# A change to a kernel

A Trainium2 kernel in raw Bass. Each change is traced through the code before it is run; then its result is given, and at the end why.

## The inputs

From the reference program:

~~~python
D_MODEL = 1024
BATCH = 1
SEQ = 512
DEPTH = 1
CTX_LEN = 256
GRID_W = 64
HEAD_DIM = 128
N_Q_HEADS = D_MODEL // HEAD_DIM
N_KV_HEADS = N_Q_HEADS // 4
GQA_GROUP = N_Q_HEADS // N_KV_HEADS
ROPE_AXIS_DIM = HEAD_DIM // 2
ROPE_THETA = 10000.0
Q_BLOCK = 128
CONV_DIM = D_MODEL
CONV_WIDTH = 31
PEER_HEADS = 8
PEER_N_KEYS = 128
PEER_EXPERTS = PEER_N_KEYS * PEER_N_KEYS
PEER_TOPK = 16
PEER_KEY_DIM = 256
PEER_HALF = PEER_KEY_DIM // 2
PEER_CHUNK = 128
N_MOD = 6
EPS = 1e-6
Q_W = N_Q_HEADS * HEAD_DIM
KV_W = N_KV_HEADS * HEAD_DIM
IN_SPLITS = (Q_W, Q_W + KV_W, Q_W + 2 * KV_W, Q_W + 2 * KV_W + 2 * CONV_DIM, Q_W + 2 * KV_W + 2 * CONV_DIM + D_MODEL)
IN_W = IN_SPLITS[-1] + D_MODEL
DEPTH_2 = 2
CHUNK = 64
CONV_CH = 512
CONV_WIDTH_2 = 3
GLA_HEADS = 4
GLA_DK = 64
GLA_DV = 128
GLA_KW = GLA_HEADS * GLA_DK
GLA_VW = GLA_HEADS * GLA_DV
GATE_RANK = 16
GATE_NORMALIZER = 16.0
GATE_LOG_MIN = -1.0
MIX_WIDTH = CONV_CH + GLA_VW
D_FF = 2816
N_EXPERTS = 8
TOP_K = 2
def setup_inputs(seed=0):
    out = dict(first_inputs(seed))
    for name, value in second_inputs(seed + 1).items():
        if name != "x":
            out[name + "_2"] = value
    return out
def setup_inputs(seed=0):
    import zlib
    import numpy as np
    out = dict(_drawn_inputs(seed))
    spreads = {}
    factors = {'ctx': 3.351,
     'b_mod': 2.731,
     'q_norm_g': 8.0,
     'k_norm_g': 8.0,
     'conv_b': 7.305,
     'conv_ln_b': 8.0,
     'gk_b_2': 8.0,
     'gla_norm_w_2': 8.0}
    for name, (base, spread) in spreads.items():
        noise = np.random.default_rng([zlib.crc32(name.encode()), seed]).standard_normal(out[name].shape)
        drawn = base * np.exp(spread * noise) if base else spread * noise
        out[name] = __import__('jax').numpy.asarray(drawn.astype(out[name].dtype))
    for name, factor in factors.items():
        out[name] = (out[name] * factor).astype(out[name].dtype)
    return out
~~~

## The kernel

This version passes the check below. Parts that the changes do not touch are left out, as marked.

~~~python
from contextlib import ExitStack, contextmanager
import numpy as np
import concourse.bass as bass
from concourse import mybir
F32 = mybir.dt.float32
U32 = mybir.dt.uint32
I32 = mybir.dt.int32
F32R = mybir.dt.float32r
ACT = mybir.ActivationFunctionType
ALU = mybir.AluOpType
AX = mybir.AxisListType
ds = bass.ds
P = 128
D = 1024
KT = D // P
T = 512
# ... lines 17 to 25 left out
PH, PTOP, PKEYS = 8, 16, 128
# ... lines 27 to 32 left out
FF = 2816
FT = FF // P
NE = 8
# ... lines 36 to 40 left out
BLOCKS = (TOP2 * T) // P + NE - 1
DOUBLES = 4
SINGLES = BLOCKS - 2 * DOUBLES
FC = 2 * P
STEPS = FF // FC
HALF_FT = FT // 2
LOW = -3.0e38
ROWS = 20
# ... lines 49 to 55 left out
MOE_ORDER = [(0, 0), (1, 0)] + [x for c in range(1, STEPS) for x in ((0, c), (1, c), (2, c - 1))] + [(2, STEPS - 1)]
MOE_SLABS = len(MOE_ORDER)
ROUNDED = 3
# ... lines 59 to 63 left out
    at = 0
    for name, width in (
        ("b_mod", NMOD), ("norm1", KT), ("norm2", KT), ("final", KT), ("qk_gain", HEADS + KV_HEADS),
        ("k_gain", 1), ("conv_w", KT * TAPS), ("conv_b", KT), ("cln_g", KT), ("cln_b", KT),
        ("ada_b", 2 * NMOD), ("ln1_g", 2 * KT), ("ln1_b", 2 * KT), ("ln2_g", 2 * KT), ("ln2_b", 2 * KT),
        ("gk_b", 2 * 2), ("gla_g", 2), ("conv2_w", 2 * CONV2 * TAPS2), ("conds", 2 * KT),
    ):
# ... lines 71 to 76 left out
    at = 0
    for name, width in (("ident", P), ("ones", P), ("perm", P), ("causal", P), ("before", P),
                        ("pair", 2 * P), ("iota", P), ("cos", T), ("sin", T), ("carry", T), ("half", 2)):
# ... lines 80 to 85 left out
        self.sem, self.base = sem, 0
    def at(self, n):
        return self.base + n
    def close(self, n):
        self.base += n
# ... lines 91 to 97 left out
class Program:
# ... lines 99 to 103 left out
        self.used = 0
# ... lines 105 to 108 left out
    def sig(self, name):
        if name not in self.signals:
            self.signals[name] = Signal(self.ctx.enter_context(self.nc.semaphore(name)))
        return self.signals[name]
    def vec(self, name, i=0, n=1):
        at, _ = VECTORS[name]
        return self.vectors[:, ds(at + i, n)]
    def const(self, name, rows=P, a=0, b=None):
        at, w = CONSTS[name]
# ... lines 118 to 168 left out
    def take(self, eng, first, n, out_of_bank, width=SLOTS):
# ... lines 170 to 184 left out
    def round_slab(self, act, s, base, i):
# ... lines 186 to 192 left out
        act.activation(s.high[:, i % 2, :], self.ring[(base + i) % SLOTS][:, 0:D], ACT.Copy).then_inc(rounded.sem, 1)
    def split_slabs(self, pool, s, base, n):
        rounded, split = self.sig("slab_rounded"), self.sig("slab_split")
        for i in range(n):
            high, low = s.third if i == 2 and s.third is not None else (s.high[:, i % 2, :], s.low[:, i % 2, :])
            pool.wait_ge(rounded.sem, rounded.at(i + 1))
            pool.tensor_tensor(low, self.ring[(base + i) % SLOTS][:, 0:D], high.bitcast(F32), ALU.subtract).then_inc(split.sem, 1)
    def round_source(self, act, s, src):
        rounded = self.sig("h_rounded")
        for k in range(KT):
            act.activation(s.hhigh[:, k, :], src[:, k, :], ACT.Copy).then_inc(rounded.sem, 1)
# ... lines 204 to 232 left out
    def normalise(self, src, width, eps, outs, centre=False, also=None, averages=True):
# ... lines 234 to 240 left out
        with nc.Block() as block:
# ... lines 242 to 244 left out
            def _(act):
# ... lines 246 to 251 left out
                for k in range(KT):
                    act.wait_ge(scaled.sem, scaled.at(k + 1))
                    for n, (dst, func, scale, bias) in enumerate(outs):
# ... lines 255 to 258 left out
                        if bias is None:
                            act.activation(dst[:, k, 0:width], at, ACT.Copy, scale=scale(k)).then_inc(normed.sem, 1)
# ... lines 261 to 332 left out
    def spin(self, pe, n, at=None):
# ... lines 334 to 346 left out
        at = slice(k * P, (k + 1) * P)
# ... lines 348 to 352 left out
    def fine_pair(self, pe, s):
        split = self.sig("slab_split")
        pe.wait_ge(self.taken, self.used - SLOTS + 2)
# ... lines 356 to 358 left out
    def fine_rest(self, pe, s):
        for j in range(2, SLOTS):
            pe.wait_ge(self.taken, self.used + j - SLOTS + 1)
            self.fine(pe, s, ready=None, halves=s.third if j == 2 else None)(j, j).then_inc(self.slab_used, 1)
# ... lines 363 to 374 left out
        at = s.mring[n % ROW_SLOTS]
# ... lines 376 to 387 left out
        at = layer * NMOD
        self.add_bias(dve, self.mod2[:, at:at + NMOD], self.vec("ada_b", at, NMOD), NMOD)
        for n, part in enumerate((1, 2, 4, 5)):
# ... lines 391 to 395 left out
    def begin(self, s):
        nc, d, sig = self.nc, self.d, self.sig
# ... lines 398 to 413 left out
        def scalar(act):
# ... lines 415 to 424 left out
            act.activation(s.conds[:], self.vec("conds", 0, 2 * KT), ACT.Silu).then_inc(ready.sem, 1)
            act.wait_ge(conded.sem, conded.at(16))
            act.activation(self.crow[:], self.crow[:], ACT.Silu).then_inc(awake.sem, 1)
# ... lines 428 to 499 left out
        def close():
            for signal, n in ((squared, 2 * KT), (summed, 2), (rooted, 2), (inverted, 2), (scaled, 2 * KT), (normed, KT), (context, KT),
                              (cooked, 2), (ready, 1), (conded, 16), (awake, 3)):
                signal.close(n)
            for signal in rows:
                signal.close(16)
        return scalar, tensor, vector, close
    def project(self, s):
        nc = self.nc
        free, tapped, kept = self.sig("gate_slot_free"), self.sig("tapped"), self.sig("conv_kept")
# ... lines 510 to 516 left out
        with nc.Block() as block:
# ... lines 518 to 542 left out
            def _(pool):
                rounded, split = self.sig("slab_rounded"), self.sig("slab_split")
                def add(c):
                    pool.wait_ge(kept.sem, kept.at(c + 1))
# ... lines 547 to 558 left out
            def _(act):
                def kv(i):
# ... lines 561 to 563 left out
                    if i < 2:
                        act.activation(s.kc[:, i, :], self.side[:, i, 0:CTX], ACT.Copy)
                        act.activation(s.qk[:, HEADS + i, :], bank, ACT.Copy).then_inc(self.taken, 1)
                    else:
                        g = slice((i - 2) * P, (i - 1) * P)
                        act.activation(s.v[:, TT:ST, g], self.side[:, i, 0:CTX].rearrange("p (a c) -> p a c", c=P), ACT.Copy)
                        act.activation(s.v[:, 0:TT, g], bank.rearrange("p (a c) -> p a c", c=P), ACT.Copy).then_inc(self.taken, 1)
                def keep(c):
                    act.wait_ge(tapped.sem, tapped.at(TAPS * (c + 1)))
                    act.activation(s.conv[:, c, :], self.side[:, c % 2, :], ACT.Copy).then_inc(kept.sem, 1)
# ... lines 574 to 582 left out
                for i in range(N):
# ... lines 584 to 588 left out
                    if part < 2:
                        if part == 0:
                            act.wait_ge(free.sem, free.at(c + 1))
                        act.activation(s.ab[:, 2 * (c % 2) + part, :], bank, ACT.Copy if part else ACT.Sigmoid).then_inc(self.taken, 1)
                    elif other < HEADS:
                        act.activation(s.qk[:, other, :], bank, ACT.Copy).then_inc(self.taken, 1)
# ... lines 595 to 601 left out
            def _(dve):
# ... lines 603 to 606 left out
                for c in range(KT):
# ... lines 608 to 612 left out
                    if c >= 2:
                        dve.wait_ge(kept.sem, kept.at(c - 1))
# ... lines 615 to 628 left out
    def conv_out(self, s, gain, bias):
# ... lines 630 to 635 left out
        with self.nc.Block() as block:
# ... lines 637 to 655 left out
            def _(act):
# ... lines 657 to 663 left out
                for k in range(KT):
                    act.wait_ge(scaled.sem, scaled.at(k + 1))
                    act.activation(self.h[:, k, :], s.conv[:, k, :], ACT.Silu, scale=gain(k), bias=bias(k)).then_inc(normed.sem, 1)
                act.wait_ge(second.sem, second.at(32))
                act.activation(self.crow[:], self.crow[:], ACT.Silu).then_inc(self.sig("cond_ready").sem, 1)
# ... lines 669 to 690 left out
        for signal in (centred, squared, scaled, normed):
# ... lines 692 to 699 left out
    def attend(self, s):
        sig = self.sig
        squared, summed, rooted, inverted = sig("h_squared"), sig("h_summed"), sig("h_rooted"), sig("h_inverted")
        tabled, turned, products, rotated = sig("q_staged"), sig("h_turned"), sig("h_products"), sig("h_rotated")
# ... lines 704 to 707 left out
        weighted, kept = sig("weighted"), sig("kept")
# ... lines 709 to 722 left out
        def flips(half):
            return self.side[:, half, :].rearrange("p (a n) -> p a n", n=P)
        with self.nc.Block() as block:
# ... lines 726 to 730 left out
            def _(pe):
                def turn(i):
                    unit, out = turns[i]
                    if i >= EARLY:
                        pe.wait_ge(rotated.sem, rotated.at(i - 2))
                    pe.matmul(out, s.turn[:, 0 if unit < HEADS else 1, :], s.qk[:, unit, :], start=True, stop=True).then_inc(turned.sem, 1)
# ... lines 737 to 753 left out
                def weigh(head):
# ... lines 755 to 757 left out
                    if head:
                        pe.wait_ge(kept.sem, kept.at(head))
# ... lines 760 to 762 left out
                def column_sums(first, n, into):
                    for i in range(first, first + n):
                        unit, column = order[i]
# ... lines 766 to 797 left out
            def _(act):
                for j, unit in enumerate((0, HEADS)):
                    act.activation(s.turn[:, j, :], self.const("perm"), ACT.Copy, scale=self.vec("qk_gain", unit)).then_inc(tabled.sem, 1)
                for i, (unit, column) in enumerate(order):
                    act.activation(s.sq[i], unit, ACT.Square).then_inc(squared.sem, 1)
# ... lines 803 to 805 left out
                for c in range(KEYS):
                    act.activation(s.diag[:, c, :], self.const("ident"), ACT.Copy, scale=s.inv[:, c:c + 1]).then_inc(lined.sem, 1)
# ... lines 808 to 815 left out
                def move(n):
# ... lines 817 to 820 left out
                    act.activation(s.pt[:, head % 2, 0:4, tile * P:(tile + 1) * P], flips(0), ACT.Copy).then_inc(moved_a.sem, 1)
                def keep(head):
                    act.wait_ge(weighted.sem, weighted.at(head + 1))
                    act.activation(s.o[:, head, :], self.side[:, 2, :], ACT.Copy).then_inc(kept.sem, 1)
# ... lines 825 to 834 left out
            def _(dve):
                def rotate(i, part):
                    unit, out = turns[i]
                    at = s.qk[:, unit, :]
                    if part == 0:
                        dve.tensor_tensor(s.cosx[:, i % 2, :], at, s.cos[:, 0 if unit < HEADS else 1, :], ALU.mult).then_inc(products.sem, 1)
                        dve.wait_ge(turned.sem, turned.at(i + 1))
                        dve.tensor_tensor(s.sinx[:, i % 2, :], out, self.const("sin"), ALU.mult).then_inc(products.sem, 1)
                    else:
                        dve.wait_ge(products.sem, products.at(2 * i + 2))
                        if i < EARLY:
                            dve.wait_ge(squared.sem, squared.at(i + 2 if unit < HEADS else i + 1))
# ... lines 847 to 863 left out
                def move(n):
# ... lines 865 to 868 left out
                    dve.tensor_copy(s.pt[:, head % 2, 4:ST, tile * P:(tile + 1) * P], flips(1)[:, 0:ST - 4, :]).then_inc(moved_b.sem, 1)
                for j, unit in enumerate((HEADS, 0)):
                    dve.tensor_scalar(s.cos[:, 1 - j, :], self.const("cos"), self.vec("qk_gain", unit), None, ALU.mult).then_inc(ranked.sem, 1)
# ... lines 872 to 907 left out
        for signal in (scored, topped, biased, powered, inverse, probable, flipped, moved_a, moved_b):
# ... lines 909 to 989 left out
    def flip_tiles(self, src, dst, to_natural, after=None, ahead=False):
# ... lines 991 to 995 left out
        with self.nc.Block() as block:
# ... lines 997 to 1013 left out
            def _(dve):
                for i in range(n):
                    t, k0 = where(i)
                    dve.wait_ge(flipped.sem, flipped.at(i + 1))
                    if to_natural:
                        last = dve.tensor_copy(dst[:, t, k0 * P:(k0 + 4) * P], self.side[:, i % 4, :])
                    elif after is None:
                        last = dve.tensor_copy(dst[:, k0:k0 + 4, t * P:(t + 1) * P],
                                               self.side[:, i % 4, :].rearrange("p (a c) -> p a c", c=P))
                    else:
                        for j in range(4):
                            last = after(dve, k0 + j, t, self.side[:, i % 4, j * P:(j + 1) * P])
                    last.then_inc(copied.sem, 1)
# ... lines 1027 to 1096 left out
    def experts(self, s, gain, shift, out_gain, final, next_gain, next_shift):
        sig, d = self.sig, self.d
# ... lines 1099 to 1139 left out
        with self.nc.Block() as block:
# ... lines 1141 to 1145 left out
            def _(pool):
# ... lines 1147 to 1149 left out
                def free(row):
                    if row >= ROWS:
                        used, count = consumer[row - ROWS]
                        pool.wait_ge(used.sem, used.at(count))
# ... lines 1154 to 1258 left out
            def _(act):
# ... lines 1260 to 1262 left out
                for i in range(FIRST):
                    act.wait_ge(first_made.sem, first_made.at(i // 2 + 1))
                    act.activation(first_pq(i), first_bank(i), ACT.Copy).then_inc(first_kept.sem, 1)
                for i in range(FIRST):
                    act.wait_ge(first_scored.sem, first_scored.at(i // 2 + 1))
                    act.activation(s.sk[:, i, 0:P], self.bank[:, 2 + i % 2, 0:P], ACT.Copy).then_inc(first_staged.sem, 1)
# ... lines 1269 to 1271 left out
                def keep(i):
                    if i >= 2:
                        act.wait_ge(scored.sem, scored.at(i - 1))
                    act.wait_ge(self.slab_used, base + i + 1)
                    act.activation(s.pq[:, i % 2, new(i)], self.bank[:, i % 2, new(i)], ACT.Copy).then_inc(self.taken, 1)
                def stage(i):
                    act.wait_ge(scored.sem, scored.at(i + 1))
                    act.activation(s.sk[:, i, new(i)], self.bank[:, 2 + i % 2, new(i)], ACT.Copy).then_inc(staged.sem, 1)
# ... lines 1280 to 1283 left out
                def line(g, j):
# ... lines 1285 to 1287 left out
                    act.activation(s.diag[:, place % DIAGS, :], self.const("ident"), ACT.Copy, scale=s.coef[:, g % 2, j:j + 1]).then_inc(lined.sem, 1)
                def copy(t):
                    act.wait_ge(pe_used.sem, pe_used.at(PTOP * PH * (t + 1)))
                    act.activation(s.y, sums, ACT.Copy).then_inc(y_copied.sem, 1)
# ... lines 1292 to 1339 left out
            def _(pe):
# ... lines 1341 to 1378 left out
                def add_row(g, j):
                    row, t = v_row(g, j), g // PH
                    first, last = g % PH == 0 and j == 0, g % PH == PH - 1 and j == PTOP - 1
# ... lines 1382 to 1438 left out
        for j, signal in enumerate(landed):
            signal.close(16 * len([row for row in consumer if row % ROWS == j]))
        row_used.close(PTOP * HEADS_ALL + len(ON_DVE))
        for signal in (pe_used, lined):
            signal.close(LINES)
        for signal in (coefficient, gelued, soft, powered, weighted):
# ... lines 1445 to 1458 left out
        for signal in (flipped, y_copied, y_flipped, y_squared, y_summed, y_rooted, y_scaled):
# ... lines 1460 to 1463 left out
    def mix_in(self, s, layer, gain=None, bias=None, gains=None, biases=None, scale=None, shift=None):
        base = self.used
        sig = self.sig
        chain, low, gate, split = sig("mix_chain"), sig("low"), sig("decay"), sig("slab_split")
        N, QK, V = 24, 16, 20
        with self.nc.Block() as block:
# ... lines 1470 to 1505 left out
            def _(act):
                def flat(tile, i):
                    act.activation(tile, self.bank[:, i % SLOTS, :], ACT.Copy).then_inc(self.taken, 1 if i < QK - 1 else 1 + V - QK)
# ... lines 1509 to 1519 left out
                act.activation(s.low_rank[0:16, :], self.side[0:16, 0, :], ACT.Copy).then_inc(low.sem, 1)
# ... lines 1521 to 1545 left out
                for i in range(V, N):
                    next_slab(i)
                    act.activation(s.gate[:, i - V, :], self.bank[:, i % SLOTS, :], ACT.Silu).then_inc(self.taken, 1)
# ... lines 1549 to 1551 left out
                def step(instruction):
                    instruction.then_inc(chain.sem, 1)
                    n[0] += 1
                    dve.wait_ge(chain.sem, chain.at(n[0]))
# ... lines 1556 to 1595 left out
    def attend_linearly(self, s, layer, gain):
        base = self.used
        sig = self.sig
# ... lines 1599 to 1603 left out
        moved, x_summed, averaged = sig("residual_chain"), sig("x_summed"), sig("averaged")
        half = self.const("half")
# ... lines 1606 to 1610 left out
        with self.nc.Block() as block:
# ... lines 1612 to 1675 left out
            def _(act):
# ... lines 1677 to 1681 left out
                def round_chunk(k):
                    act.activation(s.hhigh[:, k, :], s.y[:, k, :], ACT.Copy).then_inc(rounded.sem, 1)
# ... lines 1684 to 1706 left out
            def _(dve):
# ... lines 1708 to 1752 left out
                for i in range(KT):
# ... lines 1754 to 1756 left out
                    dve.scalar_tensor_tensor(self.x[:, i, :], self.x[:, i, :], ALPHA, self.stat[:, i % 2, :], ALU.mult, ALU.add).then_inc(moved.sem, 1)
                    dve.wait_ge(moved.sem, moved.at(i + 1))
# ... lines 1759 to 1762 left out
        for signal in (masked, scored, weighed, parted, made, squared, lined, spread):
# ... lines 1764 to 1775 left out
    def dense_up(self, s, gain, bias, gains, biases, scale, shift):
# ... lines 1777 to 1779 left out
        with self.nc.Block() as block:
# ... lines 1781 to 1793 left out
            def _(act):
                def high(f):
                    act.wait_ge(made.sem, made.at(f + 1))
                    act.activation(s.hidden[0][:, f, :], s.ab[2 * (f % 2)], ACT.Copy).then_inc(halved.sem, 1)
# ... lines 1798 to 1800 left out
                for i in range(N):
# ... lines 1802 to 1807 left out
                    act.activation(s.ab[2 * (f % 2) + part], self.bank[:, i % SLOTS, :], ACT.Copy if part else ACT.Silu).then_inc(self.taken, 1)
# ... lines 1809 to 1814 left out
            def _(dve):
                def low(f):
                    dve.wait_ge(halved.sem, halved.at(f + 1))
                    dve.tensor_tensor(s.hidden[1][f], s.ab[2 * (f % 2)], s.hidden[0][:, f, :].bitcast(F32), ALU.subtract).then_inc(done.sem, 1)
# ... lines 1819 to 1823 left out
        for signal in (made, halved, done):
# ... lines 1825 to 1828 left out
    def dense_down(self, s, gain):
# ... lines 1830 to 1835 left out
        with self.nc.Block() as block:
# ... lines 1837 to 1873 left out
            def _(act):
                def round_slab(i):
# ... lines 1876 to 1878 left out
                    act.activation(s.high[:, i % 2, :], self.ring[(base + i) % SLOTS][:, 0:WIDTH], ACT.Copy).then_inc(rounded.sem, 1)
# ... lines 1880 to 1884 left out
                act.activation(self.crow[:, 1, :], self.crow[:, 1, :], ACT.Silu).then_inc(ready.sem, 1)
# ... lines 1886 to 1920 left out
    def route(self, s, gain, bias, gains, biases, scale, shift):
        sig, d = self.sig, self.d
        centred, squared, summed, rooted = sig("centred"), sig("squared"), sig("summed"), sig("rooted")
        inverted, scaled, normed = sig("inverted"), sig("scaled"), sig("normed")
        flipped, copied, stored = sig("tiles_flipped"), sig("tiles_copied"), sig("tokens_stored")
        routed, member, ranked, chain = sig("routed"), sig("member"), sig("ranked"), sig("route_chain")
        weights, numbered, marked, placed = sig("route_exp"), sig("numbered"), sig("places_marked"), sig("slots_placed")
        at = 2 * KT * 16
# ... lines 1929 to 1932 left out
        with self.nc.Block() as block:
            @block.sync
            def _(sp):
                for t in range(TT):
                    sp.wait_ge(copied.sem, copied.at(TT + t + 1))
                    sp.dma_start(s.tokens[t * P:(t + 1) * P, :], s.hn[:, t, :]).then_inc(stored.sem, 16)
                sp.wait_ge(stored.sem, stored.at(16 * TT))
# ... lines 1940 to 1978 left out
            def _(act):
                def copy(f):
                    half, t = divmod(f, TT)
                    act.wait_ge(flipped.sem, flipped.at(f + 1))
                    act.activation(s.hn[:, t, half * T:(half + 1) * T], self.side[:, 2 + f % 2, :], ACT.Copy).then_inc(copied.sem, 1)
# ... lines 1984 to 1998 left out
            def _(dve):
# ... lines 2000 to 2003 left out
                def step(instruction):
                    also(instruction)
                    dve.wait_ge(chain.sem, chain.at(n[0]))
# ... lines 2007 to 2048 left out
                places = self.const("iota", b=BLOCKS).unsqueeze(2).to_broadcast([P, BLOCKS, NE])
# ... lines 2050 to 2092 left out
                s.steps = n[0]
# ... lines 2094 to 2105 left out
        stored.close(16 * TT)
        routed.close(1)
        member.close(1)
        ranked.close(2)
        chain.close(s.steps)
        weights.close(2)
        numbered.close(1)
        marked.close(1)
        placed.close(1)
    def run_experts(self, s):
        sig, d = self.sig, self.d
# ... lines 2117 to 2122 stand in the diff
        assert MOE_SLABS % MOE_SLOTS == 0 and MOE_SLABS % ROUNDED == 0
        weights = d["moe"].rearrange("e s p n -> (e s) p n")
        s.turn_bank = self.bank[:, 2, :].rearrange("p (m n) -> p m n", m=2)
        SLAB = {part: i for i, part in enumerate(MOE_ORDER)}
        PER = MOE_SLABS // MOE_SLOTS
        AFTER = 2 * DOUBLES
        x_flipped, x_copied = sig("tiles_flipped"), sig("tiles_copied")
        FLIPS = TT * KT // 4
        def double(i):
            return dict(step=2 * i + 1, doubles=i, width=2, block=3 * i + 1, place=[2 * i, 2 * i + 1], ring=[1, 2], flips=[(3 * i + 3, 0)])
        def single(i):
            return dict(step=2 * i, doubles=i, width=1, block=3 * i, place=[2 * DOUBLES + i], ring=[0],
                        flips=[(3 * i + 1, 1), (3 * i + 2, 2)])
        def tail(j):
            n = 3 * DOUBLES + j
            return dict(step=AFTER + j, doubles=DOUBLES, width=1, block=n, place=[2 * DOUBLES + DOUBLES + j], ring=[j],
                        flips=[(n + 1, 1), (n + 2, 2)] if j == 0 else [])
# ... lines 2140 to 2146 stand in the diff
        def buffers(of, c):
            return slice(0, 2) if of["width"] == 2 else slice(c % 2, c % 2 + 1)
        with self.nc.Block() as block:
            @block.sync
            def _(sp):
                def slabs(of, column):
                    e = sp.value_load(s.owner[0:1, ds(column, 1)], min_val=0, max_val=NE - 1)
                    for i in range(MOE_SLABS):
                        sp.wait_ge(split.sem, split.at(MOE_SLABS * of["step"] + i + 1))
                        if i == s.kept_over:
                            sp.wait_ge(x_kept.sem, x_kept.at(16 * TT))
                        sp.dma_start(s.wring[i % MOE_SLOTS], weights[ds(e * MOE_SLABS + i, 1)].rearrange("a p n -> (a p) n")
                                     ).then_inc(landed[i % MOE_SLOTS].sem, 16)
                with sp.Fori(0, DOUBLES) as i:
                    slabs(single(i), i + DOUBLES)
                    slabs(double(i), i)
                for j in range(TAILS):
                    slabs(tail(j), 2 * DOUBLES + j)
            @block.gpsimd
            def _(pool):
                def gather(n, place):
                    pool.wait_ge(flipped.sem, flipped.at(2 * n + 2))
                    pool.nop(nofuse=True)
                    pool.tensor_copy(s.number[:], s.slot_token[:, ds(place, 1)]).then_inc(numbered.sem, 1)
# ... lines 2171 to 2174 left out
                def gathers(of):
                    for u in range(of["width"]):
                        gather(of["block"] + u, of["place"][u])
                with pool.Fori(0, DOUBLES) as i:
                    gathers(single(i))
                    gathers(double(i))
                for j in range(TAILS):
                    gathers(tail(j))
            @block.tensor
            def _(pe):
# ... lines 2185 to 2187 left out
                    for k in range(4):
                        mm = pe.transpose(self.bank[:, 3, k * P:(k + 1) * P], s.xs[:, (4 * half + k) * P:(4 * half + k + 1) * P], self.const("ident"))
                    mm.then_inc(flipped.sem, 1)
                def step(of):
                    width, unit, at_step = of["width"], STEPS * of["step"], MOE_SLABS * of["step"]
                    flips = when(of)
                    def slab(part, c):
                        i = SLAB[part, c]
                        pe.wait_ge(split.sem, split.at(MOE_SLOTS + at_step + i + 1))
# ... lines 2197 to 2214 stand in the diff
                                mm = pe.transpose(self.bank[:, 2, m * FC + kk * P:m * FC + (kk + 1) * P], s.hidden[:, m, kk * P:(kk + 1) * P],
                                                  self.const("ident"))
                        mm.then_inc(turned.sem, 1)
                    def down(c, between=None):
                        high, low = slab(2, c)
                        pe.wait_ge(moved.sem, moved.at(unit + c + 1))
                        if c == 0:
                            pe.wait_ge(kept.sem, kept.at(of["block"] + 1))
                        for u in range(width):
                            m = turned_at(of, c).start + u
                            for kk in range(2):
                                for half in range(2):
                                    if between is not None and (u, kk, half) == (0, 1, 1):
                                        between()
                                    at = slice(kk * D + half * T, kk * D + (half + 1) * T)
                                    for n, (x, w) in enumerate(((s.ht, high), (s.ht, low), (s.htlow, high))):
                                        mm = pe.matmul(self.side[:, 2 * u + half, :], x[:, m, kk * P:(kk + 1) * P], w[:, at],
                                                       start=c == 0 and kk == 0 and n == 0, stop=False)
                        mm.then_inc(used.sem, 1)
                    def last_down():
                        c = STEPS - 1
                        high, low = slab(2, c)
                        pe.wait_ge(ht_rounded.sem, ht_rounded.at(unit + c + 1))
                        for pairs in (((s.ht, high), (s.ht, low)), ((s.htlow, high),)):
                            if len(pairs) == 1:
                                pe.wait_ge(moved.sem, moved.at(unit + c + 1))
                            for u in range(width):
                                m = turned_at(of, c).start + u
                                for half in range(2):
                                    for kk in range(2):
                                        at = slice(kk * D + half * T, kk * D + (half + 1) * T)
# ... lines 2246 to 2248 left out
                        mm.then_inc(used.sem, 1)
                    pe.wait_ge(ready.sem, ready.at(2 * (of["block"] + width) + 1))
                    for c in range(STEPS):
# ... lines 2252 to 2254 left out
                        if c in flips:
                            flip(flips[c][0], flips[c][2])
                        gate_up(1, c)
                        if c:
                            down(c - 1, between=(lambda: turn(STEPS - 1)) if c == STEPS - 1 else None)
# ... lines 2260 to 2271 left out
                for i in range(DOUBLES):
                    step(single(i))
                    step(double(i))
                for j in range(TAILS):
                    step(tail(j))
            @block.scalar
            def _(act):
                act.activation(s.mark[:], self.eps[EPS], ACT.Copy).then_inc(used.sem, ROUNDED)
                def round_slab(step, i):
# ... lines 2281 to 2297 stand in the diff
                        m = buffers(of, c)
                        act.wait_ge(turned.sem, turned.at(unit + c + 1))
                        act.activation(s.ht[:, turned_at(of, c), :], s.turn_bank[:, m, :], ACT.Copy).then_inc(ht_rounded.sem, 1)
                    for c in range(STEPS):
                        if c:
                            round_slab(n, 3 * c + 1)
# ... lines 2304 to 2312 stand in the diff
                        round_slab(n + 1, 0)
                    move(STEPS - 1)
# ... lines 2315 to 2322 stand in the diff
                    act.activation(s.xn[:, t, half * T:(half + 1) * T], self.side[:, 2 + f % 2, :], ACT.Copy, scale=ALPHA).then_inc(x_copied.sem, 1)
                for t in range(TT):
                    act.wait_ge(x_copied.sem, x_copied.at(TT + t + 1))
                    act.dma_start(s.kept_x[t * P:(t + 1) * P, :], s.xn[:, t, :]).then_inc(x_kept.sem, 16)
# ... lines 2327 to 2337 stand in the diff
            def _(dve):
                def x_half(n, ring, half):
                    turned_x = self.bank[:, 3, :].rearrange("p (k n) -> p k n", n=P)
                    at = slice(4 * half, 4 * half + 4)
                    dve.wait_ge(flipped.sem, flipped.at(2 * n + half + 3))
                    dve.tensor_copy(s.xt[:, ring, at, :], turned_x).then_inc(x_rounded.sem, 1)
                    dve.wait_ge(x_rounded.sem, x_rounded.at(2 * n + half + 1))
                    dve.tensor_tensor(s.xlow[:, ring, at, :], turned_x, s.xt[:, ring, at, :].bitcast(F32), ALU.subtract).then_inc(ready.sem, 1)
                def split_slab(step, i):
                    dve.wait_ge(rounded.sem, rounded.at(MOE_SLABS * step + i + 1))
                    dve.tensor_tensor(s.low[:, i % ROUNDED, :], s.wring[i % MOE_SLOTS], s.high[:, i % ROUNDED, :].bitcast(F32), ALU.subtract
                                      ).then_inc(split.sem, 1)
                def step(of, last=False):
                    n = of["step"]
                    unit = STEPS * n
                    flips = when(of)
                    def move(c):
                        m = buffers(of, c)
                        dve.wait_ge(ht_rounded.sem, ht_rounded.at(unit + c + 1))
                        at = turned_at(of, c)
                        dve.tensor_tensor(s.htlow[:, at, :], s.turn_bank[:, m, :], s.ht[:, at, :].bitcast(F32), ALU.subtract).then_inc(moved.sem, 1)
                    for c in range(STEPS):
                        m = buffers(of, c)
                        if c:
                            split_slab(n, 3 * c + 1)
                            move(c - 1)
# ... lines 2364 to 2370 stand in the diff
                    move(STEPS - 1)
                    if not last:
                        for i in range(AHEAD):
                            split_slab(n + 1, i)
                dve.memset(s.begun[:, 0:1], 0.0).then_inc(split.sem, MOE_SLOTS)
                dve.memset(s.begun[:, 1:2], 0.0).then_inc(flipped.sem, 2)
                dve.memset(s.begun[:, 2:3], 0.0).then_inc(ready.sem, 1)
                split_slab(0, 0)
                for half in range(2):
                    x_half(0, 0, half)
                for i in range(1, AHEAD):
                    split_slab(0, i)
                with dve.Fori(0, DOUBLES) as i:
                    step(single(i))
                    step(double(i))
                for j in range(TAILS):
                    step(tail(j), last=j == TAILS - 1)
        steps = DOUBLES + SINGLES
        used.close(MOE_SLABS * steps + ROUNDED)
        rounded.close(MOE_SLABS * steps)
        split.close(MOE_SLABS * steps + MOE_SLOTS)
        gathered.close(16 * BLOCKS)
        numbered.close(BLOCKS)
# ... lines 2394 to 2401 stand in the diff
        stored[0].close(16 * steps)
        stored[1].close(16 * DOUBLES)
        for signal in landed:
            signal.close(16 * PER * steps)
    def finish(self, s):
        sig = self.sig
        rows = [sig(f"row_landed{j}") for j in range(TOP2 * TT)]
        lined, spread, back, loaded = sig("diagonal"), sig("side_ready"), sig("x_back"), sig("last_loaded")
        weighed, chain, added, summed = sig("row_used"), sig("route_chain"), sig("merged"), sig("summed")
        centred, squared, rooted, inverted = sig("centred"), sig("squared"), sig("rooted"), sig("inverted")
# ... lines 2412 to 2414 left out
        with self.nc.Block() as block:
            @block.sync
            def _(sp):
                sp.dma_start(s.xn, s.kept_x.rearrange("(t p) n -> p t n", p=P)).then_inc(back.sem, 16)
                sp.dma_start(s.last, self.d["last"]).then_inc(loaded.sem, 16)
# ... lines 2420 to 2424 left out
            def _(pool):
                for t in range(TT):
                    for c in range(TOP2):
                        j = c * TT + t
                        pool.indirect_dma_start(out=s.rows[:, j, :], out_offset=None, in_=s.slots_y,
# ... lines 2430 to 2437 left out
            def _(act):
                def weigh(t):
                    act.wait_ge(rows[t].sem, rows[t].at(16))
                    act.activation(s.y[:, t, :], s.rows[:, t, :], ACT.Copy, scale=s.w[:, 0, t:t + 1]).then_inc(weighed.sem, 1)
# ... lines 2442 to 2444 left out
                for k in range(KT):
                    act.activation(s.diag[:, k, :], self.const("ident"), ACT.Copy, scale=self.cooked[:, 10, k:k + 1]).then_inc(lined.sem, 1)
# ... lines 2447 to 2456 left out
            def _(dve):
# ... lines 2458 to 2476 left out
                def shape(t):
                    dve.wait_ge(squared.sem, squared.at(t + 1))
                    at = s.y[:, t, :]
                    dve.scalar_tensor_tensor(at, at, s.below[:, t:t + 1], s.last[:, 0, :], ALU.add, ALU.mult).then_inc(normed.sem, 1)
# ... lines 2481 to 2486 left out
                for t in range(TT):
# ... lines 2488 to 2491 left out
                    dve.scalar_tensor_tensor(at, at, s.inv[:, t:t + 1], s.last[:, 1, :], ALU.mult, ALU.add).then_inc(scaled.sem, 1)
    def build(self):
        nc, d = self.nc, self.d
        with self.ctx:
# ... lines 2496 to 2699 left out
            with ExitStack() as scope:
# ... lines 2701 to 2707 left out
                s.slots_y = nc.dram_tensor("slot_rows", (BLOCKS * P, D), F32, kind="Internal").ap()
# ... lines 2709 to 2777 left out
        sem = self.ctx.enter_context(nc.semaphore("dumped"))
# ... lines 2779 to 2804 left out
        at, w = CONSTS[name]
# ... lines 2806 to 2885 left out
~~~

## The check

Each version is built for the chip and then run in the instruction-level simulator with its race detector on. The run must end, and the outputs must be finite and agree with the reference within bounds. A version can fail by a data race, a semaphore race, a deadlock, NaN or inf, wrong values, a read of memory that it has not written, or a refusal by the build. The simulator fills memory that was never written with NaN and refuses most reads of bytes that still belong to an earlier tile. The race detector takes semaphore waits and drains, with what follows from them, as order. Queue order serves between TensorE's matmuls and transposes, except in the row-tile case below; on another engine it does not order a compute instruction's write after an earlier compute instruction's read, whatever the distance. It also counts as data races, when nothing orders them, two engines on one PSUM bank and 32-partition quadrant, reads included; two matmuls from different row tiles of one tiling mode into one bank and quadrant; and two Pool instructions in which different Q7 cores both read or both write the same 16 partitions, the cores being counted from each operand's start partition. A wait on an engine's compute instruction covers its earlier compute instructions. Most reads of SBUF or PSUM bytes last written under another tensor's name are refused, padding included.

## Change 1, to the kernel above

~~~diff
--- before.py
+++ after.py
@@ -2117,6 +2117,7 @@
         used, gathered, numbered = sig("moe_used"), sig("slots_gathered"), sig("slots_numbered")
         flipped, x_rounded, ready = sig("x_flipped"), sig("x_rounded"), sig("x_ready")
         lit, hidden, turned, moved = sig("pair_silu"), sig("pair_hidden"), sig("hidden_turned"), sig("hidden_moved")
+        first_gated = sig("first_block_gated")
         rounded, split, ht_rounded = sig("slab_rounded"), sig("slab_split"), sig("hidden_rounded")
         kept, stored, x_kept = sig("kept"), [sig(f"rows_stored{u}") for u in range(2)], sig("x_kept")
         landed = [sig(f"expert_slab_landed{j}") for j in range(MOE_SLOTS)]
@@ -2140,7 +2141,10 @@
         TAILS = SINGLES - DOUBLES
         assert TAILS == XTILES
         def when(of):
-            return {2 * n + 2 + half: (q, ring, half % 2) for n, (q, ring, half) in enumerate((q, ring, half) for q, ring in of["flips"] for half in range(2))}
+            return {4 * n + 2 + half: (q, ring, half % 2) for n, (q, ring, half) in enumerate((q, ring, half) for q, ring in of["flips"] for half in range(2))}
+        def hidden_count(of, c, u=None):
+            halves = of["doubles"] + (1 if of["width"] == 2 and (c or u == of["width"] - 1) else 0)
+            return STEPS * of["step"] + halves + c + 1
         def turned_at(of, c):
             first = 2 * (c % 2) if of["width"] == 2 else c % 2
             return slice(first, first + of["width"])
@@ -2197,18 +2201,22 @@
                         return s.high[:, i % ROUNDED, :], s.low[:, i % ROUNDED, :]
                     def gate_up(part, c):
                         high, low = slab(part, c)
-                        if part == 0 and c > 2 - width:
-                            pe.wait_ge(hidden.sem, hidden.at(unit + c + width - 2))
+                        if part == 0 and c > 2 - width and (width == 1 or c > 1):
+                            pe.wait_ge(hidden.sem, hidden.at(hidden_count(of, c + width - 3)))
                         for u in range(width):
+                            if part == 0 and c == 1 and width == 2:
+                                pe.wait_ge(hidden.sem, hidden.at(hidden_count(of, 0, u)))
                             x, xlow = s.xt[:, of["ring"][u]], s.xlow[:, of["ring"][u]]
                             for k in range(KT // 2):
                                 at = slice(k * 2 * FC, (k + 1) * 2 * FC)
                                 for n, (xx, w) in enumerate(((x, high), (x, low), (xlow, high))):
                                     mm = pe.matmul(self.bank[:, buffers(of, c).start + u, :], xx[:, part * KT // 2 + k, :], w[:, at],
                                                    start=part == 0 and k == 0 and n == 0, stop=part == 1 and k == KT // 2 - 1 and n == 2)
+                            if part == 1 and c == 0 and width == 2 and u == 0:
+                                mm.then_inc(first_gated.sem, 1)
                         mm.then_inc(used.sem, 1)
                     def turn(c):
-                        pe.wait_ge(hidden.sem, hidden.at(unit + c + 1))
+                        pe.wait_ge(hidden.sem, hidden.at(hidden_count(of, c, width - 1)))
                         for u in range(width):
                             m = buffers(of, c).start + u
                             for kk in range(2):
@@ -2281,17 +2289,17 @@
                     act.wait_ge(landed[i % MOE_SLOTS].sem, landed[i % MOE_SLOTS].at(16 * (PER * step + i // MOE_SLOTS + 1)))
                     act.wait_ge(used.sem, used.at(MOE_SLABS * step + i + 1))
                     act.activation(s.high[:, i % ROUNDED, :], s.wring[i % MOE_SLOTS], ACT.Copy).then_inc(rounded.sem, 1)
-                def keep(of):
+                def keep(of, u):
                     block, places = of["block"], of["place"]
                     before = of["step"], of["doubles"]
-                    for u in range(of["width"]):
-                        act.wait_ge(stored[u].sem, stored[u].at(16 * before[u]))
-                        act.activation(s.ys[u][:, 0:T], self.side[:, 2 * u, :], ACT.Copy)
-                        act.activation(s.ys[u][:, T:D], self.side[:, 2 * u + 1, :], ACT.Copy).then_inc(kept.sem, 1)
-                        act.wait_ge(kept.sem, kept.at(block + u + 2))
-                        act.dma_start(s.slots_y.rearrange("(b p) n -> b p n", p=P)[ds(places[u], 1)].rearrange("a p n -> (a p) n"), s.ys[u]
-                                      ).then_inc(stored[u].sem, 16)
-                def step(of, last=False):
+                    act.wait_ge(used.sem, used.at(ROUNDED + MOE_SLABS * (of["step"] + 1)))
+                    act.wait_ge(stored[u].sem, stored[u].at(16 * before[u]))
+                    act.activation(s.ys[u][:, 0:T], self.side[:, 2 * u, :], ACT.Copy)
+                    act.activation(s.ys[u][:, T:D], self.side[:, 2 * u + 1, :], ACT.Copy).then_inc(kept.sem, 1)
+                    act.wait_ge(kept.sem, kept.at(block + u + 2))
+                    act.dma_start(s.slots_y.rearrange("(b p) n -> b p n", p=P)[ds(places[u], 1)].rearrange("a p n -> (a p) n"), s.ys[u]
+                                  ).then_inc(stored[u].sem, 16)
+                def step(of, previous=None, last=False):
                     width, n = of["width"], of["step"]
                     unit = STEPS * n
                     def move(c):
@@ -2304,9 +2312,17 @@
                             move(c - 1)
                             round_slab(n, 3 * c + 2)
                         else:
+                            if previous is not None:
+                                keep(previous, 0)
                             round_slab(n, 3)
+                            if previous is not None and previous["width"] == 2:
+                                keep(previous, 1)
+                            if width == 2:
+                                act.wait_ge(first_gated.sem, first_gated.at(of["doubles"] + 1))
+                                act.activation(s.hidden[:, 0, :], self.bank[:, 0, 0:FC], ACT.Silu).then_inc(lit.sem, 1)
                         act.wait_ge(used.sem, used.at(ROUNDED + MOE_SLABS * n + SLAB[1, c] + 1))
-                        act.activation(s.hidden[:, buffers(of, c), :], self.bank[:, buffers(of, c), 0:FC], ACT.Silu).then_inc(lit.sem, 1)
+                        at = slice(1, 2) if width == 2 and c == 0 else buffers(of, c)
+                        act.activation(s.hidden[:, at, :], self.bank[:, at, 0:FC], ACT.Silu).then_inc(lit.sem, 1)
                         if 0 < c < STEPS - 1:
                             round_slab(n, 3 * c + 3)
                     if not last:
@@ -2315,8 +2331,8 @@
                     if not last:
                         for i in range(1, AHEAD):
                             round_slab(n + 1, i)
-                    act.wait_ge(used.sem, used.at(ROUNDED + MOE_SLABS * (n + 1)))
-                    keep(of)
+                    else:
+                        keep(of, 0)
                 for f in range(FLIPS):
                     half, t = divmod(f, TT)
                     act.wait_ge(x_flipped.sem, x_flipped.at(f + 1))
@@ -2327,11 +2343,12 @@
                 for i in range(AHEAD):
                     round_slab(0, i)
                 act.activation(s.mark[:], self.eps[EPS], ACT.Copy).then_inc(kept.sem, 1)
+                step(single(0))
                 with act.Fori(0, DOUBLES) as i:
-                    step(single(i))
-                    step(double(i))
-                for j in range(TAILS):
-                    step(tail(j), last=j == TAILS - 1)
+                    step(double(i), previous=single(i))
+                    step(single(i + 1), previous=double(i))
+                for j in range(1, TAILS):
+                    step(tail(j), previous=tail(j - 1), last=j == TAILS - 1)
                 act.wait_ge(stored[0].sem, stored[0].at(16 * (DOUBLES + SINGLES)))
                 act.wait_ge(stored[1].sem, stored[1].at(16 * DOUBLES))
             @block.vector
@@ -2364,7 +2381,11 @@
                         if c in flips:
                             x_half(*flips[c])
                         split_slab(n, 3 * c + 2 if c else 3)
-                        dve.wait_ge(lit.sem, lit.at(unit + c + 1))
+                        if c == 0 and of["width"] == 2:
+                            dve.wait_ge(lit.sem, lit.at(hidden_count(of, 0, 0)))
+                            dve.tensor_tensor(s.hidden[:, 0, :], self.bank[:, 0, FC:2 * FC], s.hidden[:, 0, :], ALU.mult).then_inc(hidden.sem, 1)
+                            m = slice(1, 2)
+                        dve.wait_ge(lit.sem, lit.at(hidden_count(of, c, of["width"] - 1)))
                         dve.tensor_tensor(s.hidden[:, m, :], self.bank[:, m, FC:2 * FC], s.hidden[:, m, :], ALU.mult).then_inc(hidden.sem, 1)
                         if 0 < c < STEPS - 1:
                             split_slab(n, 3 * c + 3)
@@ -2394,8 +2415,11 @@
         flipped.close(2 * BLOCKS + 2)
         x_rounded.close(2 * BLOCKS)
         ready.close(2 * BLOCKS + 1)
-        for signal in (lit, hidden, turned, ht_rounded, moved):
+        for signal in (turned, ht_rounded, moved):
             signal.close(STEPS * steps)
+        for signal in (lit, hidden):
+            signal.close(STEPS * steps + DOUBLES)
+        first_gated.close(DOUBLES)
         kept.close(BLOCKS + 1)
         x_flipped.close(FLIPS)
         x_copied.close(FLIPS)
~~~

### Trace

1. Hunks, in order.
 - Names: adds the semaphore `first_gated`.
 - `when`: the key of the flip table goes from `2 * n + 2 + half` to `4 * n + 2 + half`. This touches PE `flip` (bank 3), DVE `x_half` (`s.xt`, `s.xlow`) and semaphores `flipped`, `x_rounded`, `ready`.
 - New `hidden_count` for `lit` and `hidden`.
 - PE `gate_up` and `turn`: waits by `hidden_count`, in `gate_up` per buffer in doubles at c = 1, banks 0 and 1; an increment of `first_gated` at c = 0.
 - ACT `keep(of, u)`: one buffer at a time, with a `used` wait inside; reads `self.side`, writes `s.ys[u]`.
 - ACT `step(of, previous, last)`: keeps move into the next step; Silu is split at c = 0 in doubles.
 - ACT loop: `single(0)` is peeled, then pairs, then tails 1 and 2.
 - DVE: the product at c = 0 in doubles is split.
 - Closes: `lit` and `hidden` gain DOUBLES; `first_gated` closes DOUBLES.

2. Constants. BLOCKS = (2·512)/128 + 7 = 15, from T = 512 and the two experts per token that the inputs give. DOUBLES = 4, SINGLES = 7, STEPS = 2816/256 = 11, MOE_SLABS = 2 + 30 + 1 = 33, TAILS = 3.

3. `when` by hand. The inner generator yields one entry per (flip, half), so `n` counts entries, not blocks. For a single, `flips=[(3 * i + 1, 1), (3 * i + 2, 2)]` gives four entries with n = 0, 1, 2, 3 and half = 0, 1, 0, 1.
 - Old keys: 2, 5, 6, 9. All lie below 11.
 - New keys: 2, 7, 10 and 4·3 + 2 + 1 = 15.
 A double has one flip, so its keys are 2 and 7. `tail(0)` has two flips and gets 2, 7, 10, 15 as well.
 Is key 15 ever looked up? Both users stand in `for c in range(STEPS):`, with c from 0 to 10: PE `if c in flips:` and DVE `if c in flips: x_half(*flips[c])`. Neither reaches 15. For `single(0)` the lost entry is (block 2, ring 2, half 1).

4. Does anything else supply that half? On DVE the whole of `step` is printed: the c loop, `move(STEPS - 1)`, and `split_slab` of the next step. Outside it, `x_half` is called only in `for half in range(2): x_half(0, 0, half)`. Some PE lines (2252 to 2254, 2260 to 2271) are left out, but a PE transpose there would not raise `ready`, whose increments come from `x_half` and one memset.

5. `ready`, relative to its base.
 - `dve.memset(s.begun[:, 2:3], 0.0).then_inc(ready.sem, 1)`: 1.
 - Block 0, halves 0 and 1: 3.
 - `single(0)`: PE waits `ready.at(2 * (0 + 1) + 1)` = 3, met.
 - During it, c = 2 gives (1, 1, 0): 4; c = 7 gives (1, 1, 1): 5; c = 10 gives (2, 2, 0): 6.
 - `double(0)` has block 1 and width 2: PE waits for 2·(1 + 2) + 1 = 7.
 The count stands at 6. Can DVE raise it while PE waits? The next `x_half` is in `double(0)` at c = 2. DVE must first pass c = 0, where it waits `lit.at(hidden_count(of, 0, 0))`.

6. That `lit` count: `double(0)` has step 1, doubles 0, and with c = 0, u = 0 halves = 0, so 11 + 0 + 0 + 1 = 12. `single(0)` gives 11. The twelfth is ACT's Silu after `first_gated.at(1)`, which PE raises in `gate_up(1, 0)` of `double(0)`, after its `ready` wait. ACT stops even earlier: `round_slab(1, 3)` needs `used.at(33 + 3 + 1)` = 37, while the count is 3 + 33 = 36 until PE finishes its first slab of `double(0)`. PE waits for DVE, DVE for ACT, ACT for PE. The cycle is closed with no other source.

7. Does `single(0)` reach that point? `hidden_count` for a single with doubles 0 is 11·0 + c + 1. In `gate_up` at c ≥ 2 the wait is on `hidden_count(of, c - 2)` = c - 1, the old value. For the flip at c = 10, DVE `x_half(2, 2, 0)` waits `flipped` 2·2 + 0 + 3 = 7: memset 2, block 0 two, block 1 two, block 2 one, total 7. The gather of block 2 needs `flipped.at(6)`, reached at c = 7. The gather of block 3 needs 8, so Pool stalls too. The waits inside `flip` are left out; if one of them blocked, the result would also be a stall.

8. The split waits in doubles, had they been reached. Bank 0 is written by PE in `gate_up` u = 0; `first_gated` rides the last matmul of that buffer, and ACT reads bank 0 only after it while PE writes bank 1. The Trainium skill states that matmuls complete in program order, so that increment covers the buffer. DVE reads bank 0 after `lit`, and PE re-enters bank 0 at c = 1 only after `hidden_count(of, 0, 0)`; bank 1 waits for u = 1. For `double(0)` these are 12 and 13, and at c = 1 the count is 11 + 1 + 1 + 1 = 14. No unordered pair appears.

9. The deferred keeps. `keep(previous, 0)` waits `used.at(3 + 33·(step + 1))`, the full count of the previous step, and then reads side banks 0 and 1. PE rewrites them only in `down(0)`, after `kept.at(of["block"] + 1)`. For `double(0)` that is 2: one from the memory mark and one from block 0's keep. ACT issues the keep before the `round_slab` on which PE's later slab depends, so this part makes no cycle of its own.

10. The ACT peel. The loop runs double(0), single(1), …, double(3), single(4). `single(4)` has step 8, block 12, place 12, and `tail(0)` has the same step 8, block 12, place 12. Tails 1 and 2 follow with previous 0 and 1, and the last one keeps itself. Every block is kept once: the counts agree with `kept.close(BLOCKS + 1)`.
 The closes of `lit` and `hidden` are 11·11 + 4 = 125, matching one extra per double.

11. Weighing. The split products and moved keeps close. The flip table does not: key 15 exceeds the last trip c = 10, so one half of block 2 is never transposed into `s.xt`, and `ready` stops at 6 where PE needs 7. This holds on every schedule and is met at the start of `double(0)`. No stale ring half can be multiplied first, because that same `ready` wait stands before the matmuls. The forecast is a hang in which PE, DVE, ACT and Pool all wait.

Verdict before the run: it deadlocks (chance of passing: 3 in 100).

### Result

The version deadlocked.

~~~text
DeadlockException: Deadlock detected!
simulate(): machine quiescent with 7 timeline(s) still parked — deadlock:
  Core 0: DVE waits for ACT, ACT waits for PE, PE waits for DVE.
  The program has branches, so an instruction said to be still to come may never run.
  Core 0: DVE is stuck at I-29545 (TensorTensor, kernel.py:2365): slab_rounded (Sem133) is 204 and must be >= 205. ACT I-28409 (Activation, kernel.py:2291) would add 1, but ACT is stuck at it; 128 more instructions would add to it.
  Core 0: ACT is stuck at I-28409 (Activation, kernel.py:2291): moe_used (Sem225) is 36 and must be >= 37. PE I-21563 (Matmult, kernel.py:2213) would add 1, but comes 24 instructions after I-21539, where PE is stuck; 329 more instructions would add to it.
  Core 0: PE is stuck at I-21539 (EventSemaphore, just before kernel.py:2213): x_ready (Sem229) is 6 and must be >= 7. DVE I-29333 (TensorTensor, kernel.py:2362) adds 1 on each pass of its loop, and DVE is stuck in that loop at I-29545; 7 more instructions would add to it.
  Core 0: SP is stuck at I-30414 (FusedRegOps, just before kernel.py:2162): slab_split (Sem131) is 213 and must be >= 214. DVE I-29283 (TensorTensor, kernel.py:2365) adds 1 on each pass of its loop, and DVE is stuck in that loop at I-29545; 161 more instructions would add to it.
  Core 0: PL is stuck at I-20895 (EventSemaphore, just before kernel.py:2174): x_flipped (Sem174) is 11 and must be >= 12. PE I-21709 (Matmult, kernel.py:2193) would add 1, but comes 160 instructions after I-21539, where PE is stuck; 19 more instructions would add to it.
~~~

## Trying a fix

Steps 3 to 5 found it: key 15 lies beyond the last c = 10, so `x_ready` stays at 6 and PE needs 7. ACT's `moe_used` 36 of 37 is step 6's. DVE stops earlier than step 6 says, on `slab_rounded` 204 of 205. The key formula must give every half a trip.

~~~diff
--- before.py
+++ after.py
@@ -2142,5 +2142,5 @@
         assert TAILS == XTILES
         def when(of):
-            return {4 * n + 2 + half: (q, ring, half % 2) for n, (q, ring, half) in enumerate((q, ring, half) for q, ring in of["flips"] for half in range(2))}
+            return {2 * n + 2 + half: (q, ring, half % 2) for n, (q, ring, half) in enumerate((q, ring, half) for q, ring in of["flips"] for half in range(2))}
         def hidden_count(of, c, u=None):
             halves = of["doubles"] + (1 if of["width"] == 2 and (c or u == of["width"] - 1) else 0)
~~~

Keys become 2, 5, 6 and 9 for two flips and 2 and 5 for one, all below 11, so `ready` reaches 7 before `double(0)`. The split products and the moved keeps stay, and they now run for the first time past `single(0)`. Their counts were recounted: 12 and 13 at the first double, 125 at the close, 16 for `kept`. What remains is a race or stall resting on the left-out lines of `flip` and the PE step, which looks unlikely. Chance of passing: 90 in 100.

The patched version passed the check.

The pass confirms the key line as the fault. The patch cures it: every half gets a trip, and the split products and moved keeps stay. One moved keep had run before the patch, contrary to "for the first time past `single(0)`": ACT was parked at `round_slab(n, 3)` of `double(0)`, which comes after `keep(previous, 0)`. The patch gives up the wider spacing of the flips. Another formula in `when` with distinct keys up to c = 10 could also supply the half, but none was run. The pass does not prove each kept hunk alone, and the patched version was not run on a chip.

## Why change 1 failed

The rule comes from the code: an entry of `when` takes effect only if its key is a trip of `for c in range(STEPS):`. Before the change the largest key was 9, below 11, and nothing in the loop checks that every key was used. A chip would hang too: the Trainium skill names unsatisfiable semaphore waits as a cause of hangs.

The trace in hindsight. Steps 3 to 6 decided it. DVE parks at `split_slab`, ahead of the `lit` wait that step 6 also traced.

One false detail, in step 9: "PE rewrites them only in `down(0)`". Every `down(c)` writes `self.side[:, 2 * u + half, :]`; `down(0)` is merely the first, and carries the `kept` wait.

Step 7 left open the waits inside `flip`, which are not printed; the count of `ready` at the stall shows that three flips of `single(0)` ran. The split products and moved keeps, closed in steps 8 to 10, are also in the patched version.

To carry over. When work is spread over loop trips by a computed key, list every key of every table and compare the largest with the last trip. Then count the semaphore that the dropped trip would have raised against its next wait.
